# A change to a kernel

A Trainium2 kernel in Tile. Each change is traced through the code before it is run; then its result is given, and at the end why.

## The inputs

From the reference program:

~~~python
D_MODEL = 2048
BATCH = 1
SEQ = 256
DEPTH = 1
CHUNK = 64
N_MIXERS = 2
EPS = 1e-6
GLA_HEADS = 4
GLA_KEY_WIDTH = D_MODEL // 2
GLA_VAL_WIDTH = D_MODEL
GLA_DK = GLA_KEY_WIDTH // GLA_HEADS
GLA_DV = GLA_VAL_WIDTH // GLA_HEADS
GLA_GATE_RANK = 16
GLA_GATE_TEMP = 16.0
GLA_IN_WIDTH = 2 * GLA_KEY_WIDTH + 2 * GLA_VAL_WIDTH + GLA_GATE_RANK
S5_WIDTH = D_MODEL // 2
S5_GROUP = 16
S5_GROUPS = S5_WIDTH // S5_GROUP
S5_STATE = 64
S5_DT_MIN = 1e-3
S5_DT_MAX = 1e-1
S5_EIG_CLIP = -1e-4
MLP_HIDDEN = 4 * D_MODEL
N_HEADS = 8
HEAD_DIM = 128
ATTN_W = N_HEADS * HEAD_DIM
MOBA_BLOCK = 256
MOBA_TOPK = 3
MOBA_QCHUNK = 64
N_BUCKETS = 32
MAX_DISTANCE = 128
LRU_W = D_MODEL // 2
LRU_BLOCKS = 8
LRU_BW = LRU_W // LRU_BLOCKS
LRU_CONV = 4
LRU_C = 8.0
SC_W = D_MODEL // 2
SC_CONV = 3
D_FF = 4 * D_MODEL
N_BRANCH = 3
IN_SPLITS = (ATTN_W, ATTN_W, ATTN_W, LRU_W, LRU_W, SC_W, SC_W, SC_W, N_BRANCH * D_MODEL)
N_IN = sum(IN_SPLITS)
_drawn_inputs = setup_inputs
def setup_inputs(seed=0):
    out = dict(first_inputs(seed))
    for name, value in second_inputs(seed + 1).items():
        if name != "x":
            out[name + "_2"] = value
    return out
def setup_inputs(seed=0):
    import zlib
    import numpy as np
    out = dict(_drawn_inputs(seed))
    spreads = {}
    factors = {'gla_o_norm': 5.062,
     'mlp_norm': 2.989,
     'norm_mix_g_2': 2.793,
     'gate_b_2': 8.0,
     'rel_table_2': 6.578,
     'lru_ba_2': 64.0,
     'lru_bx_2': 28.693,
     'norm_mlp_g_2': 11.793,
     'final_g_2': 7.798,
     'lru_conv_b_2': 7.747}
    for name, (base, spread) in spreads.items():
        noise = np.random.default_rng([zlib.crc32(name.encode()), seed]).standard_normal(out[name].shape)
        drawn = base * np.exp(spread * noise) if base else spread * noise
        out[name] = __import__('jax').numpy.asarray(drawn.astype(out[name].dtype))
    for name, factor in factors.items():
        out[name] = (out[name] * factor).astype(out[name].dtype)
    return out
~~~

## The kernel

This version passes the check below. Parts that the changes do not touch are left out, as marked.

~~~python
import math
from contextlib import ExitStack
import numpy as np
import concourse.bass as bass
from concourse import mybir
from concourse.masks import make_identity
F32 = mybir.dt.float32
F32R = mybir.dt.float32r
AF = mybir.ActivationFunctionType
ALU = mybir.AluOpType
AX = mybir.AxisListType
D = 2048
S = 256
KB = 512
EPS = 1e-6
LOOK = 3
RAW = 3
BUDGET = 1
WARM = 8
NSLOT = 26
class Job:
    def __init__(self, w, kts, act, ev, key, need=None, pre=None, swap=False):
        self.w, self.kts, self.act, self.ev, self.key, self.swap = w, kts, act, ev, key, swap
        self.need = need or (lambda kt: ())
        self.pre = pre
def two_blocks(tc, A, out):
    nc = tc.nc
    es = ExitStack()
    with es:
        cp = es.enter_context(tc.tile_pool(name="cp", bufs=1))
        rawp = es.enter_context(tc.tile_pool(name="rawp", bufs=RAW))
        whp = es.enter_context(tc.tile_pool(name="whp", bufs=LOOK + 1))
        slp = es.enter_context(tc.tile_pool(name="slp", bufs=NSLOT))
        t2p = es.enter_context(tc.tile_pool(name="t2p", bufs=5))
        t1p = es.enter_context(tc.tile_pool(name="t1p", bufs=6))
        smp = es.enter_context(tc.tile_pool(name="smp", bufs=24))
        ps = es.enter_context(tc.tile_pool(name="ps", bufs=2, space=bass.MemoryType.PSUM))
        dr = es.enter_context(tc.tile_pool(name="dr", bufs=1, space=bass.MemoryType.DRAM))
        es.enter_context(tc.manual_schedule())
        V, ACT, PE, POOL = nc.vector, nc.scalar, nc.tensor, nc.gpsimd
        def slot(shape, dt=F32, name="s"):
            return slp.tile(shape, dt, name=name, tag="s")
        def t2(name="t2", shape=(128, 512)):
            return t2p.tile(list(shape), F32, name=name, tag="t2")
        def t1(name="t1"):
            return t1p.tile([128, 256], F32, name=name, tag="t1")
        def sm(n, name="sm"):
            return smp.tile([128, n], F32, name=name, tag="sm")
        def tpt(shape, name="tp"):
            return ps.tile(shape, F32, name=name, tag="tp", bufs=2)
        def flat(ap):
            return ap.rearrange("p a b -> p (a b)")
        active, gens = [], {}
        turn = {"now": None, "held": None}
        def start(key, gen):
            rec = [gen, None, False, key]
            gens[key] = rec
            active.append(rec)
            return rec
        def advance(rec):
            outer, turn["now"] = turn["now"], rec
            try:
                rec[1] = next(rec[0]) or 0
            except StopIteration:
                rec[2] = True
                active.remove(rec)
            turn["now"] = outer
        def done(key):
            return key in gens and gens[key][2]
        def tick():
            ready = []
            for rec in list(active):
                w = rec[1]
                if rec[2]:
                    continue
                if w is None:
                    advance(rec)
                elif isinstance(w, tuple):
                    if done(w):
                        ready.append(rec)
                elif w > 0:
                    rec[1] -= 1
                else:
                    ready.append(rec)
            for rec in ready[:BUDGET if len(active) < 5 else BUDGET + 1]:
                if not rec[2]:
                    advance(rec)
        def drain(key):
            rec = gens[key]
            while not rec[2]:
                if isinstance(rec[1], tuple):
                    drain(rec[1])
                advance(rec)
        xres = cp.tile([128, 2, D], F32, name="xres")
        cst = cp.tile([128, 128], F32, name="cst")
        ident = cst
        cols = cp.tile([128, 164], F32, name="cols")
        colA, colB = cols[:, 0:48], cols[:, 48:164]
        ones = cp.tile([128, 128], F32, name="ones")
        chm = cp.tile([128, 256], F32, name="chm")
        Dch = cp.tile([128, 8, 4], F32, name="Dch")
        hb2 = cp.tile([128, 16], F32, name="hb2")
        sp2 = cp.tile([128, 8], F32, name="sp2")
        offB = {n: sum(k for _, k in VEC_B[:i]) for i, (n, _) in enumerate(VEC_B)}
        def bc(n, kt):
            o = offB[n] + kt
            return colB[:, o:o + 1]
# ... lines 108 to 111 left out
        def plan():
            for j in jobs:
                first = len(halves)
                for g in range(0, len(j.kts), 4):
                    ks = j.kts[g:g + 4]
                    ci = len(chunks)
                    chunks.append((j, ks))
                    for h in range(0, 4, 2):
                        halves.append([j, ci, h, ks[h:h + 2], False, False])
                halves[first][4] = True
                halves[-1][5] = True
        def dma_chunk(pieces=1, between=None):
            ci = st["dma"]
# ... lines 125 to 128 left out
            raw = rawp.tile([128, 4, KB], F32, name="raw")
# ... lines 130 to 137 left out
        def split_half(hooks=(None, None)):
# ... lines 139 to 142 left out
            j, ci, h = halves[s][:3]
            while st["dma"] <= ci:
                dma_chunk()
            src = raws[ci][:, h:h + 2, :]
            wh = whp.tile([128, 2, KB], F32R, name="wh")
            wl = whp.tile([128, 2, KB], F32R, name="wl")
            whs[s] = (wh, wl)
            if ci == 0:
                for i in range(2):
# ... lines 152 to 154 left out
                    V.tensor_tensor(wl[:, i], src[:, i], wh[:, i].bitcast(F32), op=ALU.subtract)
            else:
                ACT.activation(flat(wh), flat(src), AF.Copy)
                V.tensor_tensor(flat(wl), flat(src), flat(wh.bitcast(F32)), op=ALU.subtract)
            if h == 2:
                del raws[ci]
                while st["dma"] < min(ci + RAW + 1, len(chunks)) and not st["hold"]:
                    dma_chunk()
        def mm(o, l, r, a, b):
            PE.matmul(o, l, r, start=a, stop=b)
        def swapped(s, acc, x, wh, wl, first, last):
            def long(n, i):
                mm(acc[n], wh[:, i, n * 128:(n + 1) * 128], flat(x[i]), first and i == 0, last and i == 1)
            def short(n, i):
                mm(acc[n][:, 0:256], wl[:, i, n * 128:(n + 1) * 128], x[i][:, 0, :], False, False)
# ... lines 170 to 172 left out
            elif first:
                order = [(f, n + m, i) for n in (0, 2) for f in (long, short) for m in range(2) for i in range(2)]
            else:
                order = [(f, n, i) for f in ((long, short) if s % 2 == 0 else (short, long)) for n, i in both]
            for f, n, i in order:
                f(n, i)
        def products(s, j, acc, x, wh, wl, first, last, toks=(0, 1)):
            if j.swap:
                swapped(s, acc, x, wh, wl, first, last)
            else:
                for i in range(2):
                    a, b = first and i == 0, last and i == 1
                    for t in toks:
                        xh = x[i][:, 0, t * 128:(t + 1) * 128]
                        xl = x[i][:, 1, t * 128:(t + 1) * 128]
                        mm(acc[t], xh, wh[:, i], a, False)
                        mm(acc[t], xh, wl[:, i], False, False)
                        mm(acc[t], xl, wh[:, i], False, b)
        def run():
            acc = None
            for s in range(len(halves)):
                j, ci, h, ks, is_first, is_last = halves[s]
                for k in ks:
                    for key in j.need(k):
                        drain(key)
                if is_first:
                    if j.pre:
                        j.pre()
                    acc = [ps.tile([128, KB], F32, name="acc", tag="acc", bufs=6) for _ in range(4 if j.swap else 2)]
                look = min(LOOK, 1 + s // 3)
                while st["split"] <= min(s + look, len(halves) - 1):
                    split_half()
                if s == len(halves) - 4:
                    for t in range(2):
                        j.ev.early(t)
                        for q in range(s, s + 4):
                            x = [j.act(k) for k in halves[q][3]]
                            if not halves[q][5]:
                                products(q, j, acc, x, *whs[q], False, q == s + 2, (t,))
                                continue
                            j.ev.most(acc, t)
                            wh, wl = whs[q]
                            for h in range(2):
                                c = slice(h * 256, (h + 1) * 256)
                                o = ps.tile([128, KB], F32, name="acc", tag="acc", bufs=6)[:, c]
                                products(q, j, [o, o], x, wh[:, :, c], wl[:, :, c], True, True, (t,))
                                j.ev.part(o, t, h)
                        j.ev.scale(t)
# ... lines 221 to 223 left out
                if is_last:
                    start(j.key, j.ev(acc))
                tick()
            while active:
                tick()
        def pair_transpose(src, pr, name="tp"):
            tp = tpt([128, 2, 256], name)
            for i in range(2):
                for t in range(2):
                    PE.transpose(tp[:, i, t * 128:(t + 1) * 128], src(t, 2 * pr + i), ident)
            return tp
        def act_tile(name):
            return slot([128, 2, 2, 256], F32R, name)
        def split_pair(dst, src, mul=None):
            h, l = dst[:, :, 0, :], dst[:, :, 1, :]
            if mul is None:
                ACT.activation(h, src, AF.Copy)
                V.tensor_tensor(l, src, h.bitcast(F32), op=ALU.subtract)
            else:
                ACT.activation(h, src, AF.Copy, scale=mul)
                V.scalar_tensor_tensor(l, src, mul, h.bitcast(F32), op0=ALU.mult, op1=ALU.subtract)
        def split_cols(dst, src, cols):
            for i in range(2):
                split_one(dst, src, i, cols[i])
        def split_one(dst, src, i, col):
            h, l = dst[:, i, 0, :], dst[:, i, 1, :]
            ACT.activation(h, src[:, i, :], AF.Copy, scale=col)
            V.scalar_tensor_tensor(l, src[:, i, :], col, h.bitcast(F32), op0=ALU.mult, op1=ALU.subtract)
        def split_any(d, src, pr, cols, mul):
            if cols is None:
                split_pair(d, src, mul)
            else:
                split_cols(d, src, cols[2 * pr:2 * pr + 2])
        def g_moves(full, turned):
            while turn["held"] is not None and turn["held"] is not turn["now"]:
                yield turn["held"][3]
            turn["held"] = turn["now"]
            blk = t2p.tile([128, 2, 4, 4, 32], F32, name="blk", tag="blk", bufs=1)
            for t in range(2):
                V.transpose(blk[:, t].rearrange("p f q c -> p (f q c)"), full(t))
            to = turned.rearrange("p f (t q c) -> p f t q c", t=2, q=4)
            fr = blk.rearrange("p t f q c -> p f t q c")
            for a in range(4):
                yield 0
                for z in range(4):
                    o, i = to[32 * z:32 * z + 32, :, :, a, :], fr[32 * a:32 * a + 32, :, :, z, :]
                    if z % 2:
                        ACT.activation(o, i, AF.Copy)
                    else:
                        V.tensor_copy(o, i)
            turn["held"] = None
        def g_turn(full, name, b, cols, mul, rest=1):
            turned = slot([128, 4, 256], F32, "turned")
            yield from g_moves(full, turned)
            for pr in range(2):
                if rest or not pr:
                    yield 0
                d = T[name, 2 * b + pr] = act_tile("a")
                split_any(d, turned[:, 2 * pr:2 * pr + 2, :], pr, cols, mul)
        def g_split(full, name, b, cols=None, mul=None):
            if b < (2 if name == "o1" else 3):
                yield from g_turn(full, name, b, cols, mul)
                return
            def src(t, i):
                return full(t)[:, i * 128:(i + 1) * 128]
# ... lines 289 to 291 left out
            for pr in range(2):
                d = T[name, 2 * b + pr] = act_tile("a")
                split_any(d, tps[pr], pr, cols, mul)
                if pr == 0:
                    yield 0
        def g_sum(acc, dst):
            for n in range(4):
                r = t1("right")
                ACT.activation(r, acc[n][:, 256:512], AF.Copy)
                V.tensor_tensor(dst[:, n, :], acc[n][:, 0:256], r, op=ALU.add)
        def g_rows_cols(acc, dst, cols=None):
            rows = []
            for t in range(2):
                y = t2("rows")
                if cols is None:
                    ACT.activation(y, acc[t], AF.Copy)
                elif t == 0:
                    ACT.activation(y, acc[t], AF.Copy, scale=cols[:, t:t + 1])
                else:
                    V.tensor_scalar(y, acc[t], cols[:, t:t + 1], None, op0=ALU.mult)
                rows.append(y)
            yield 0
            yield from g_moves(lambda t: rows[t], dst)
        def over4(ap):
            return ap[:, None, :].to_broadcast([128, 4, 256])
        def g_bcast(dst, cols):
            dgs = []
            for t in range(2):
                dg = t1("diag")[:, 0:128]
                V.tensor_scalar(dg, ident, cols[:, t:t + 1], None, op0=ALU.mult)
                dgs.append(dg)
            yield 1
            tp = tpt([128, 256], "rb")
            for t in range(2):
                mm(tp[:, t * 128:(t + 1) * 128], ones, dgs[t], True, True)
            yield 0
            V.tensor_copy(dst, tp)
# ... lines 329 to 341 left out
        def xblk(t, b):
            return xres[:, t, b * KB:(b + 1) * KB]
        def xsub(t, b, i):
            return xres[:, t, b * KB + i * 128:b * KB + (i + 1) * 128]
        def sumsq(ss, t, b):
            junk = t2("junk")
            ACT.activation(junk, xblk(t, b), AF.Square, accum_out=ss[:, t, b:b + 1])
        def total(dst, ss):
            V.tensor_reduce(dst, ss, axis=AX.X, op=ALU.add)
        T = {}
        def keep(name, n):
            T[name] = cp.tile([128, n], F32, name=name)
            return T[name]
        def stats(name):
            T[name] = cp.tile([128, 2, 4], F32, name=name)
            return T[name]
# ... lines 358 to 360 left out
        def load_x(b):
            nc.sync.dma_start(xres[:, :, b * KB:(b + 1) * KB], xd[:, :, b * KB:(b + 1) * KB])
        def load_xt(b, k0=0, k1=4, q=nc.sync):
            if b < 2 and k0 == 0:
                T["xt", b] = slot([128, 4, 256], F32, "xt")
            elif b >= 2:
                T["xt", b] = T["xt", b - 2]
            q.dma_start(T["xt", b][:, k0:k1, :], xtd[:, 4 * b + k0:4 * b + k1, :])
        def prep_xt(b):
            for pr in range(2):
                d = T["x1", 2 * b + pr] = act_tile("a")
                for i in range(2):
                    split_one(d, T["xt", b][:, 2 * pr:2 * pr + 2, :], i, colA[:, 4 * b + 2 * pr + i:4 * b + 2 * pr + i + 1])
                    yield 0
        def prep_x(name, b, cols):
            yield from g_split(lambda t: xblk(t, b), name, b, cols=cols)
        def acts(name):
            return lambda k: T[name, k // 2][:, k % 2]
        def x_need(name):
            return lambda k: ((name, k // 4),) if k >= 4 else ()
        rs1 = keep("rs1", 2)
        rs1h = keep("rs1h", 2)
        R1 = keep("R1", 256)
        R1q = keep("R1q", 256)
        def g_rs1():
# ... lines 386 to 398 left out
            V.tensor_scalar(rs1h, rs1, 0.5, None, op0=ALU.mult)
            yield from g_bcast(R1, rs1)
            V.tensor_scalar(R1q, R1, 1.0 / 16.0, None, op0=ALU.mult)
        def ev_q(hf):
            def f(acc):
                q = T["qT", hf] = slot([128, 4, 256], F32, "qT")
                if hf:
                    yield from g_rows_cols(acc, q)
                else:
                    g_sum(acc, q)
                yield ("rs1",)
                V.tensor_tensor(q, q, over4(R1q), op=ALU.mult)
            return f
        def pre_glow():
            wgl = T["wgl"] = t1p.tile([128, 16, 16], F32, name="wgl", tag="t1")
            wgu = T["wgu"] = slot([96, 1024], F32, "wgu")
            nc.sync.dma_start(wgl, w_in[:, 6144:6160].rearrange("(k p) n -> p k n", p=128))
            for i in range(6):
                nc.sync.dma_start(wgu[16 * i:16 * i + 16, :], A["gla_w_gate_up"][0])
            start(("glow",), g_glow())
        def g_glow():
# ... lines 420 to 446 left out
            E = T["E"] = [slot([128, 4, 256], F32, "E") for _ in range(2)]
            U = [slot([128, 4, 256], F32, "U") for _ in range(2)]
# ... lines 449 to 485 left out
            for hf in range(2):
                V.tensor_tensor(E[hf], E[hf], over4(R1), op=ALU.mult)
                yield 0
        def ev_k(hf):
            def f(acc):
                k = T["kT", hf] = slot([128, 4, 256], F32, "kT")
                yield from g_rows_cols(acc, k)
                yield ("glow",)
                V.tensor_tensor(k, k, T["E"][hf], op=ALU.mult)
            return f
        def ev_v(h):
            def f(acc):
                T["v", h] = slot([128, 2, KB], F32, "v")
                ACT.activation(T["v", h][:, 0, :], acc[0], AF.Copy, scale=rs1[:, 0:1])
                V.tensor_scalar(T["v", h][:, 1, :], acc[1], rs1[:, 1:2], None, op0=ALU.mult)
                start(("head", h), g_head(h))
                yield 0
            return f
        def g_head(h):
# ... lines 505 to 509 left out
            P = t2("P", (128, 384))
# ... lines 511 to 513 left out
            for c in (3, 2, 1, 0):
                r0 = 64 * (c % 2)
                base = 0 if c < 2 else 128
                o = sc[r0:r0 + 64, base + 64 * c:base + 256]
                for i in range(2):
                    mm(o, kT[:, k0 + i, 64 * c:64 * c + 64], qc[i][:, 64 * c:256], i == 0, i == 1)
                if c:
# ... lines 521 to 524 left out
                    qc = [nq[:, i, :] for i in range(2)]
                yield 1 if c else 0
            V.tensor_copy(P[0:64, 0:384], sc[0:64, 0:384])
            V.tensor_copy(P[64:128, 64:256], sc[64:128, 64:256])
# ... lines 529 to 534 left out
            for t in range(2):
                po = tpt([128, KB], "po")
                mm(po, P[:, t * 128:(t + 1) * 128], v[:, 0, :], True, t == 0)
                if t == 1:
                    mm(po, P[:, 256:384], v[:, 1, :], False, True)
                junk = t2("junk")
                ACT.activation(junk, po, AF.Square, accum_out=so[:, t:t + 1])
# ... lines 542 to 547 left out
        def ev_r(h):
            def f(acc):
                drain(("head", h))
                oh, cc = T["oh", h], T[f"cc{h}"]
                gt = []
                for t in range(2):
                    th = t2("th")
                    ACT.activation(th, acc[t], AF.Tanh, scale=rs1h[:, t:t + 1])
                    V.scalar_tensor_tensor(oh[:, t, :], th, 1.0, oh[:, t, :], op0=ALU.add, op1=ALU.mult)
                    V.scalar_tensor_tensor(oh[:, t, :], acc[t], cc[:, t:t + 1], oh[:, t, :], op0=ALU.mult, op1=ALU.mult)
                yield 1
                yield from g_split(lambda t: oh[:, t, :], "o1", h,
                                   cols=[bc("o_norm", i) for i in range(4)])
            return f
        def norm_tail(ss, n, name, cols):
            for t in range(2):
                sumsq(ss, t, n)
            yield 0
            yield from prep_x(name, n, cols)
        def finish_norm(key, ss, names):
            def g():
                tot = sm(2, "tot")
                total(tot, ss)
                rsqrt(names[0], tot, D, "n")
                V.tensor_tensor(names[1], names[0], names[0], op=ALU.mult)
                yield 0
            start(key, g())
        def ev_out1(n):
            def f(acc):
                for t in range(2):
                    V.tensor_tensor(xblk(t, n), acc[t], xblk(t, n), op=ALU.add)
                yield 0
                yield from norm_tail(T["ss2"], n, "x2", [bc("mlp_norm", 4 * n + i) for i in range(4)])
                if n == 3:
                    finish_norm("rs2", T["ss2"], (T["rs2"], T["rs2q"]))
            return f
        def job(w, c0, nk, act, ev, key, need=None, pre=None, swap=False):
            jobs.append(Job(w[:, c0:c0 + KB], list(range(nk)), act, ev, key, need, pre, swap))
        X1 = acts("x1")
        nx1 = x_need("x1")
        job(w_in, 0, 16, X1, ev_q(0), ("q", 0), nx1, swap=True)
        job(w_in, KB, 16, X1, ev_q(1), ("q", 1), pre=pre_glow)
        for hf in range(2):
            job(w_in, 1024 + hf * KB, 16, X1, ev_k(hf), ("k", hf))
        for h in range(4):
            job(w_in, 2048 + h * KB, 16, X1, ev_v(h), ("v", h))
        for h in range(4):
            job(w_in, 4096 + h * KB, 16, X1, ev_r(h), ("r", h))
        for n in range(4):
            job(A["gla_w_out"][0], n * KB, 16, acts("o1"), ev_out1(n), ("out1", n), lambda k: (("r", k // 4),))
        stats("ss2"), keep("rs2", 2), keep("rs2q", 2)
        def mlp(tag, w_up, w_down, xname, xkeys, rskey, rsq, ev_last):
            for hf in range(2):
                for jn in range(8):
                    def ev(acc, hf=hf, jn=jn):
                        ys = []
                        for t in range(2):
                            y = t2("up")
                            ACT.activation(y, acc[t], AF.Relu)
                            V.tensor_tensor(y, y, acc[t], op=ALU.mult)
                            ys.append(y)
                        yield 0
                        yield from g_turn(lambda t: ys[t], (tag, hf), jn, None, None, 0)
                    job(w_up, hf * 4096 + jn * KB, 16, acts(xname), ev, (tag + "up", hf, jn),
                        (lambda k: ((xkeys, k // 4),)) if hf == 0 and jn == 0 else None)
                for n in range(4):
                    def lhs(k, hf=hf):
                        return T[(tag, hf), k // 2][:, k % 2]
                    if hf == 0:
                        def ev(acc, n=n):
                            drain(rskey)
                            for t in range(2):
                                V.scalar_tensor_tensor(xblk(t, n), acc[t], rsq[:, t:t + 1], xblk(t, n), op0=ALU.mult, op1=ALU.add)
                            yield 0
                    else:
                        ev = ev_last(n)
                    job(w_down[hf * 4096:(hf + 1) * 4096, :], n * KB, 32, lhs, ev, (tag + "dn", hf, n),
                        (lambda k, hf=hf: ((tag + "up", hf, k // 4),)) if n == 0 else None,
                        pre=pre_dn.get((tag, hf, n)))
        def bcast(dst, ap, n):
            POOL.dma_start(dst, bass.AP(tensor=ap.tensor, offset=ap.offset, ap=[[0, 128], [1, n]]))
        pre_dn = {}
        def pre_fn():
            T["fn"] = [slot([128, 1024], F32, "fn") for _ in range(2)]
            for i in range(2):
                bcast(T["fn"][i], A["final_norm"][i * 1024:(i + 1) * 1024], 1024)
        pre_dn["m1", 1, 0] = pre_fn
        stats("ss3"), stats("ss4"), keep("r1", 2), keep("r12", 2), keep("r12s", 2), keep("r12q", 2)
        T["R12"] = R1
        def g_r12():
            tot, tot2, r2 = sm(2, "tot3"), sm(2, "tot4"), sm(2, "r2")
            r1 = T["r1"]
            total(tot, T["ss3"])
            total(tot2, T["ss4"])
            rsqrt(r1, tot, D, "r1")
            V.tensor_tensor(tot2, tot2, r1, op=ALU.mult)
            V.tensor_tensor(tot2, tot2, r1, op=ALU.mult)
            rsqrt(r2, tot2, D, "r2")
            V.tensor_tensor(T["r12"], r1, r2, op=ALU.mult)
            V.tensor_scalar(T["r12q"], T["r12"], float(128 ** -0.5), None, op0=ALU.mult)
            V.tensor_tensor(T["r12s"], T["r12"], T["r12"], op=ALU.mult)
            yield from g_bcast(T["R12"], T["r12"])
        def ev_last1(n):
            def f(acc):
                for t in range(2):
                    V.scalar_tensor_tensor(xblk(t, n), acc[t], T["rs2q"][:, t:t + 1], xblk(t, n), op0=ALU.mult, op1=ALU.add)
                for t in range(2):
                    sumsq(T["ss3"], t, n)
                    V.tensor_tensor(xblk(t, n), xblk(t, n), T["fn"][n // 2][:, (n % 2) * KB:(n % 2 + 1) * KB], op=ALU.mult)
                yield 0
                yield from norm_tail(T["ss4"], n, "x3", [bc("norm_mix", 4 * n + i) for i in range(4)])
                if n == 3:
                    start(("r12",), g_r12())
            return f
        mlp("m1", A["mlp_w_up"][0], A["mlp_w_down"][0], "x2", "out1", "rs2", T["rs2q"], ev_last1)
        w2 = A["w_in_2"][0]
        X3 = acts("x3")
        r12 = T["r12"]
        def scol(j, kt):
            o = 16 + 8 * j + kt
            return colA[:, o:o + 1]
        def rows_scaled(acc, name, dst=None):
            drain(("r12",))
            d = dst if dst is not None else slot([128, 2, KB], F32, name)
            for t in range(2):
                ACT.activation(d[:, t, :], acc[t], AF.Copy, scale=r12[:, t:t + 1])
            return d
        def ev_cols(name, scale):
            def f(acc):
                drain(("r12",))
                d = T[name] = slot([128, 4, 256], F32, "col")
                yield from g_rows_cols(acc, d, T[scale])
            return f
        def ev_sx(b):
            def f(acc):
                bs, cx = T["sb", b], T["sc", b]
                xs = slot([128, 4, 256], F32, "xs")
                g_sum(acc, xs)
                yield ("sc", b)
                yield ("sb", b)
                V.tensor_tensor(flat(cx), flat(cx), flat(xs), op=ALU.mult)
                yield 0
                for c in range(4):
                    kt = 4 * b + c
                    y, u = xs[:, c, :], cx[:, c, :]
                    V.tensor_scalar(y, u, scol(2, kt), None, op0=ALU.mult)
                    V.scalar_tensor_tensor(y[:, 1:], u[:, 0:255], scol(1, kt), y[:, 1:], op0=ALU.mult, op1=ALU.add)
                    V.scalar_tensor_tensor(y[:, 2:], u[:, 0:254], scol(0, kt), y[:, 2:], op0=ALU.mult, op1=ALU.add)
                    V.tensor_tensor(y, y, bs[:, c, :], op=ALU.mult)
                    yield 0
                for p in range(2):
                    d = T["yc", 2 * b + p] = act_tile("yc")
                    ACT.activation(d[:, :, 0, :], xs[:, 2 * p:2 * p + 2, :], AF.Copy)
                yield 0
                for p in range(2):
                    d = T["yc", 2 * b + p]
                    V.tensor_tensor(d[:, :, 1, :], xs[:, 2 * p:2 * p + 2, :], d[:, :, 0, :].bitcast(F32), op=ALU.subtract)
            return f
        def pre_lru():
            T["wa"] = slot([128, 8, 128], F32, "wa")
            T["wx"] = slot([128, 8, 128], F32, "wx")
            POOL.dma_start(T["wa"], A["lru_wa_2"][0].rearrange("g i j -> i g j"))
            POOL.dma_start(T["wx"], A["lru_wx_2"][0].rearrange("g i j -> i g j"))
        def g_lruconst():
            V.tensor_scalar(hb2[:, 0:8], colB[:, offB["ba"]:offB["ba"] + 8], 0.5, None, op0=ALU.mult)
            V.tensor_scalar(hb2[:, 8:16], colB[:, offB["bx"]:offB["bx"] + 8], 0.5, None, op0=ALU.mult)
            lam = colB[:, offB["lam"]:offB["lam"] + 8]
            e, s, q, p = sm(8, "le"), sm(8, "ls"), sm(8, "lq"), sm(8, "lp")
            ACT.activation(e, lam, AF.Abs)
            ACT.activation(e, e, AF.Exp, scale=-1.0)
            yield 0
            V.tensor_scalar(s, e, 2.0, None, op0=ALU.add)
            V.reciprocal(s, s)
            V.tensor_tensor(s, s, e, op=ALU.mult)
            V.tensor_tensor(q, s, s, op=ALU.mult)
            V.tensor_scalar(p, q, 2.0 / 17.0, 2.0 / 15.0, op0=ALU.mult, op1=ALU.add)
            for c in (13, 11, 9, 7, 5, 3, 1):
                V.tensor_tensor(p, p, q, op=ALU.mult)
                V.tensor_scalar(p, p, 2.0 / c, None, op0=ALU.add)
                if c % 4 == 1:
                    yield 0
            V.tensor_tensor(p, p, s, op=ALU.mult)
            V.tensor_scalar(q, lam, -1.0, 0.0, op0=ALU.mult, op1=ALU.max)
            V.tensor_tensor(p, p, q, op=ALU.add)
            V.tensor_scalar(sp2, p, 2.0, None, op0=ALU.mult)
            yield 0
        def ev_xr(b):
            def f(acc):
                xs = slot([128, 4, 256], F32, "xs")
                g_sum(acc, xs)
                yield ("r12",)
                V.tensor_tensor(xs, xs, over4(T["R12"]), op=ALU.mult)
                xc = T["xc", b] = slot([128, 4, 256], F32, "xc")
                for c in range(4):
                    kt = 4 * b + c
                    u, y = xs[:, c, :], xc[:, c, :]
                    V.tensor_scalar(y, u, bc("cw3", kt), bc("cb", kt), op0=ALU.mult, op1=ALU.add)
                    for d in (1, 2, 3):
                        V.scalar_tensor_tensor(y[:, d:], u[:, 0:256 - d], bc(f"cw{3 - d}", kt), y[:, d:],
                                               op0=ALU.mult, op1=ALU.add)
                    yield 0
                yield ("lc",)
                tq = T["tq", b] = slot([128, 4, 256], F32, "tq")
                iv = T["iv", b] = slot([128, 4, 256], F32, "iv")
                for c in range(4):
                    kt = 4 * b + c
                    g = tpt([128, 2, 256], "gate")
                    mm(g[:, 0, :], T["wa"][:, kt, :], xc[:, c, :], True, True)
                    mm(g[:, 1, :], T["wx"][:, kt, :], xc[:, c, :], True, True)
                    yield 0
                    tr, ti = t1("tr"), t1("ti")
                    ACT.activation(tr, g[:, 0, :], AF.Tanh, scale=0.5, bias=hb2[:, kt:kt + 1])
                    ACT.activation(ti, g[:, 1, :], AF.Tanh, scale=0.5, bias=hb2[:, 8 + kt:9 + kt])
                    ACT.activation(tq[:, c, :], tr, AF.Tanh, scale=sp2[:, kt:kt + 1], bias=sp2[:, kt:kt + 1])
                    yield 0
                    V.scalar_tensor_tensor(xc[:, c, :], ti, 1.0, xc[:, c, :], op0=ALU.add, op1=ALU.mult)
                    V.tensor_scalar(tr, tq[:, c, :], 1.0, None, op0=ALU.add)
                    V.reciprocal(iv[:, c, :], tr)
                    yield 0
                yield 0
                ACT.activation(flat(tq), flat(tq), AF.Sqrt)
                yield 0
                for c in range(4):
                    V.tensor_tensor(tq[:, c, :], tq[:, c, :], iv[:, c, :], op=ALU.mult)
                    V.tensor_tensor(tq[:, c, :], tq[:, c, :], xc[:, c, :], op=ALU.mult)
                    V.tensor_scalar(iv[:, c, :], iv[:, c, :], 2.0, -1.0, op0=ALU.mult, op1=ALU.add)
                    V.tensor_tensor_scan(xc[:, c, :], iv[:, c, :], tq[:, c, :], 0.0, op0=ALU.mult, op1=ALU.add)
                    yield 0
            return f
        def ev_gr(b):
            def f(acc):
                gs = slot([128, 4, 256], F32, "gs")
                g_sum(acc, gs)
                yield ("r12",)
                V.tensor_tensor(gs, gs, over4(T["R12"]), op=ALU.mult)
                yield 0
                th = slot([128, 4, 256], F32, "gth")
                ACT.activation(flat(th), flat(gs), AF.Square)
                yield 0
                V.tensor_scalar(flat(th), flat(th), 0.044715, 1.0, op0=ALU.mult, op1=ALU.add)
                V.tensor_tensor(flat(th), flat(th), flat(gs), op=ALU.mult)
                yield 0
                ACT.activation(flat(th), flat(th), AF.Tanh, scale=float(math.sqrt(2.0 / math.pi)))
                yield 0
                V.scalar_tensor_tensor(flat(gs), flat(th), 1.0, flat(gs), op0=ALU.add, op1=ALU.mult)
                yield ("xr", b)
                xc = T["xc", b]
                V.scalar_tensor_tensor(flat(gs), flat(gs), 0.5, flat(xc), op0=ALU.mult, op1=ALU.mult)
                yield 0
                for p in range(2):
                    d = T["yl", 2 * b + p] = act_tile("yl")
                    ACT.activation(d[:, :, 0, :], gs[:, 2 * p:2 * p + 2, :], AF.Copy)
                yield 0
                for p in range(2):
                    d = T["yl", 2 * b + p]
                    V.tensor_tensor(d[:, :, 1, :], gs[:, 2 * p:2 * p + 2, :], d[:, :, 0, :].bitcast(F32), op=ALU.subtract)
            return f
        def gate_jobs(w_o, gcol, gi, j, ylhs, yneed, first, last):
            key = (gi, j)
            def pre():
                T["gb", key] = t2p.tile([128, KB], F32, name="gb", tag="gb", bufs=2)
                bcast(T["gb", key], A["gate_b_2"][0, gcol + j * KB:gcol + (j + 1) * KB], KB)
            def ev_g(acc):
                drain(("r12",))
                th = []
                for t in range(2):
                    z = t2("gz")
                    V.scalar_tensor_tensor(z, acc[t], r12[:, t:t + 1], T["gb", key], op0=ALU.mult, op1=ALU.add)
                    th.append(z)
                T["th", key] = th
                yield 0
                for t in range(2):
                    ACT.activation(th[t], th[t], AF.Tanh, scale=0.5)
            def ev_y(acc):
                drain(("g", key))
                th = T["th", key]
                if first:
                    T["m", j] = slot([128, 2, KB], F32, "m")
                m = T["m", j]
                for t in range(2):
                    if first:
                        V.scalar_tensor_tensor(m[:, t, :], th[t], 1.0, acc[t], op0=ALU.add, op1=ALU.mult)
                    else:
                        V.scalar_tensor_tensor(th[t], th[t], 1.0, acc[t], op0=ALU.add, op1=ALU.mult)
                        V.tensor_tensor(m[:, t, :], m[:, t, :], th[t], op=ALU.add)
                if last:
                    yield 1
                    yield from g_split(lambda t: m[:, t, :], "mt", j, mul=0.5)
                else:
                    yield 0
            job(w2, 8192 + gcol + j * KB, 16, X3, ev_g, ("g", key), pre=pre)
            job(w_o, j * KB, 8, ylhs, ev_y, ("y", key), yneed)
        def pre_bias():
            rt = sm(8, "rt")[0:32, :]
# ... lines 842 to 844 left out
            def g():
                yield 2
                tb = tpt([128, 384], "tb")
                mm(tb[0:8, :], rt, oh, True, True)
                row = t2("brow", (8, 384))
                V.tensor_copy(row[:, 0:256], tb[0:8, 0:256])
                V.memset(row[:, 256:384], -3.0e38)
                scr = dr.tile([8, 384], F32, name="scr")
                scr2 = dr.tile([128, 3072], F32, name="scr2")
# ... lines 854 to 858 left out
        def pre_tz():
            drain(("bias",))
            T["tz"] = []
            scr = T["scr"]
            for p in range(4):
                z = slot([128, 2, 384], F32, "tz")
                o = scr.offset + 2 * p * 384
                POOL.dma_start(z[:, :, 0:128], bass.AP(tensor=scr.tensor, offset=o + 255, ap=[[3071, 128], [384, 2], [1, 128]]))
                POOL.dma_start(z[:, :, 128:384], bass.AP(tensor=scr.tensor, offset=o + 127, ap=[[3071, 128], [384, 2], [1, 256]]))
                T["tz"].append(z)
        def ev_av(b):
            def f(acc):
                v = rows_scaled(acc, "av")
                T["av", b] = v
                T["ya", 2 * b], T["ya", 2 * b + 1] = act_tile("ya"), act_tile("ya")
                for i in range(4):
                    start(("att", 4 * b + i), g_att(4 * b + i))
                yield 0
            return f
        def g_att(h):
# ... lines 879 to 886 left out
            s = tpt([128, KB], "as")
            mm(s[:, 0:128], qT[:, i, 0:128], kT[:, i, 0:128], True, True)
            mm(s[:, 128:384], qT[:, i, 128:256], kT[:, i, 0:256], True, True)
            yield 0
            p = t2("ap", (128, 384))
# ... lines 892 to 904 left out
                PE.transpose(tp[:, c * 128:(c + 1) * 128], p[:, (0, 128, 256)[c]:(128, 256, 384)[c]], ident)
            pt = t2("pt", (128, 384))
            yield 0
            ACT.activation(pt, tp, AF.Copy)
            yield 0
            o = tpt([128, 256], "ao")
            hs = slice(i * 128, (i + 1) * 128)
            mm(o[:, 0:256], v[:, 0, hs], pt[:, 0:256], True, False)
            mm(o[:, 128:256], v[:, 1, hs], pt[:, 256:384], False, True)
            yield 0
            ACT.activation(d[:, 0, :], o, AF.Copy)
            V.tensor_tensor(d[:, 1, :], o, d[:, 0, :].bitcast(F32), op=ALU.subtract)
        def need3(k):
            return (("m1dn", 1, k // 4),)
        for b in range(2):
            job(w2, 5120 + b * KB, 16, X3, ev_cols(("sb", b), "r12"), ("sb", b), need3 if b == 0 else None,
                pre=pre_bias if b == 0 else lambda: start(("lc",), g_lruconst()))
            job(w2, 6144 + b * KB, 16, X3, ev_cols(("sc", b), "r12s"), ("sc", b))
            job(w2, 7168 + b * KB, 16, X3, ev_sx(b), ("sx", b), pre=pre_lru if b else None, swap=True)
        for b in range(2):
            job(w2, 3072 + b * KB, 16, X3, ev_xr(b), ("xr", b), swap=True)
            job(w2, 4096 + b * KB, 16, X3, ev_gr(b), ("gr", b), swap=True)
        for j in range(4):
            gate_jobs(A["w_sc_o_2"][0], 4096, "c", j, acts("yc"), lambda k: (("sx", k // 4),), True, False)
        for b in range(2):
            job(w2, 0 + b * KB, 16, X3, ev_cols(("aq", b), "r12q"), ("aq", b), pre=pre_tz if b == 0 else None)
            job(w2, 1024 + b * KB, 16, X3, ev_cols(("ak", b), "r12"), ("ak", b))
            job(w2, 2048 + b * KB, 16, X3, ev_av(b), ("av", b))
        for j in range(4):
            gate_jobs(A["w_lru_o_2"][0], 2048, "b", j, acts("yl"), lambda k: (("xr", k // 4), ("gr", k // 4)), False, False)
        for j in range(4):
            gate_jobs(A["w_attn_o_2"][0], 0, "a", j, acts("ya"),
                      lambda k: (("av", k // 4), ("att", k)), False, True)
        stats("ss5"), keep("rs5", 2), keep("rs5q", 2)
        def ev_out2(n):
            def f(acc):
                for t in range(2):
                    V.scalar_tensor_tensor(xblk(t, n), xblk(t, n), T["r1"][:, t:t + 1], acc[t], op0=ALU.mult, op1=ALU.add)
                yield 0
                yield from norm_tail(T["ss5"], n, "x5", [bc("norm_mlp", 4 * n + i) for i in range(4)])
                if n == 3:
                    finish_norm("rs5", T["ss5"], (T["rs5"], T["rs5q"]))
            return f
        for n in range(4):
            job(A["w_out_2"][0], n * KB, 16, acts("mt"), ev_out2(n), ("out2", n), lambda k: (("y", ("a", k // 4)),))
        def pre_fg():
            T["fg"] = [slot([128, 1024], F32, "fg") for _ in range(2)]
            for i in range(2):
                bcast(T["fg"][i], A["final_g_2"][i * 1024:(i + 1) * 1024], 1024)
# ... lines 954 to 956 left out
        def ev_last2(n):
            def fgb():
                return T["fg"][n // 2][:, (n % 2) * KB:(n % 2 + 1) * KB]
            def add(acc, t):
                V.scalar_tensor_tensor(xblk(t, n), acc[t], T["rs5q"][:, t:t + 1], xblk(t, n), op0=ALU.mult, op1=ALU.add)
            def f(acc):
                for t in range(2):
                    add(acc, t)
                yield 0
                for t in range(2):
                    sumsq(T["ss6"], t, n)
                yield 0
                for t in range(2):
                    V.tensor_tensor(xblk(t, n), xblk(t, n), fgb(), op=ALU.mult)
            def early(t):
                pre = T["pre6", t] = sm(1, "pre6")
                total(pre, T["ss6"][:, t, 0:3])
                V.tensor_scalar(pre, pre, 1.0 / D, EPS, op0=ALU.mult, op1=ALU.add)
            def most(acc, t):
                V.scalar_tensor_tensor(xblk(t, n), acc[t], T["rs5q"][:, t:t + 1], xblk(t, n), op0=ALU.mult, op1=ALU.add)
            def part(o, t, h):
# ... lines 978 to 983 left out
                if h:
                    xg = T["xg", t] = t1("xg")
                    for i in range(2):
                        pre = T["pre6", t]
                        v = T["pre6", t] = sm(1, "v6")
                        V.scalar_tensor_tensor(v, T["sq6", t, i], 1.0 / D, pre, op0=ALU.mult, op1=ALU.add)
                        if i == 0:
                            V.tensor_tensor(xg, x, fgb()[:, 256:512], op=ALU.mult)
# ... lines 992 to 1013 left out
        ACT.activation(sp2[:, 0:1], ones[:, 0:1], AF.Copy)
        dma_chunk(4, between=lambda p: load_xt(0, p + 1, p + 2) if p in (1, 2) else None)
        load_xt(1, 0, 2)
        dma_chunk(2, between=lambda p: load_xt(1, 2, 4) if p == 0 else None)
        V.memset(chm, 1.0)
        V.memset(chm.rearrange("p (c s) -> p c s", s=64)[:, :, 0:1], 0.0)
        warm = tpt([128, 128], "warm")
        for i in range(WARM):
            mm(warm, ones, ones, True, True)
        for p in range(2):
            T["x1", p] = act_tile("a")
        def first(k):
            split_one(T["x1", k // 2], T["xt", 0][:, k - k % 2:k - k % 2 + 2, :], k % 2, colA[:, k:k + 1])
        st["hold"] = True
        split_half((lambda: first(0), lambda: first(1)))
        split_half((lambda: first(2), lambda: first(3)))
# ... lines 1030 to 1032 left out
        for b in range(1, 4):
            def late(b=b):
                if b > 1:
                    yield 2 * b - 3
                yield from prep_xt(b)
                if b == 1:
                    load_xt(3)
# ... lines 1040 to 1042 left out
_INS = ["x", "gla_norm", "gla_w_in", "gla_w_gate_up", "gla_b_gate", "gla_o_norm", "gla_w_out", "mlp_norm",
# ... lines 1044 to 1047 left out
VEC_B = [("mlp_norm", 16), ("o_norm", 4), ("norm_mix", 16), ("norm_mlp", 16), ("cw0", 8), ("cw1", 8), ("cw2", 8),
         ("cw3", 8), ("cb", 8), ("ba", 8), ("bx", 8), ("lam", 8)]
VECS = ["gla_norm", "sc_conv_w_2", "gla_b_gate", "mlp_norm", "gla_o_norm", "norm_mix_g_2", "norm_mlp_g_2",
        "lru_conv_w_2", "lru_conv_b_2", "lru_ba_2", "lru_bx_2", "lru_lambda_2"]
def laid_out(host):
    cols = [host[n].reshape(-1, 128).T for n in VECS]
    return {"x_t": np.ascontiguousarray(host["x"][0].T), "c_cols": np.ascontiguousarray(np.concatenate(cols, axis=1))}
def constants():
    onehot = np.zeros((32, 384), np.float32)
    for i in range(256):
        n = 255 - i
        b = n if n < 16 else min(31, 16 + int(math.log(n / 16) / math.log(8) * 16 + 1e-9))
        onehot[b, i] = 1.0
    return {"c_onehot": onehot}
def kernel(**inputs):
    import concourse.bacc as _bacc
    import concourse.tile as _tile
    from concourse.bass_utils import run_bass_kernel_spmd as _run
    nc = _bacc.Bacc("TRN2", target_bir_lowering=False, num_devices=1)
    arrays, aps = {}, {}
    host = {n: np.ascontiguousarray(inputs[n]) for n in _INS}
    host.update(laid_out(host))
    host.update(constants())
    host = {n: a for n, a in host.items() if n not in VECS}
    for n, a in host.items():
        arrays[f"in_{n}"] = a
        aps[n] = nc.dram_tensor(f"in_{n}", a.shape, mybir.dt.from_np(a.dtype), kind="ExternalInput").ap()
    out = nc.dram_tensor("out_0", (1, S, D), F32, kind="ExternalOutput").ap()
# ... lines 1076 to 1080 left out
~~~

## The check

Each version is built for the chip and then run in the instruction-level simulator with its race detector on. The run must end, and the outputs must be finite and agree with the reference within bounds. A version can fail by a data race, a semaphore race, a deadlock, NaN or inf, wrong values, a read of memory that it has not written, or a refusal by the build. The simulator fills memory that was never written with NaN and refuses most reads of bytes that still belong to an earlier tile. Tile gives a tile its slot at its first write; tiles of one tag take their slots in the order in which the code first writes them, while other ready work may be reordered; a deadlock over slots is found when the kernel is built.

## Change 1, to the kernel above

~~~diff
--- before.py
+++ after.py
@@ -65,7 +65,10 @@
                 rec[2] = True
                 active.remove(rec)
             turn["now"] = outer
+        MOVE = ("move",)
         def done(key):
+            if key == MOVE:
+                return turn["held"] is None
             return key in gens and gens[key][2]
         def tick():
             ready = []
@@ -86,6 +89,13 @@
                 if not rec[2]:
                     advance(rec)
         def drain(key):
+            if key == MOVE:
+                while turn["held"] is not None:
+                    r = turn["held"]
+                    if isinstance(r[1], tuple):
+                        drain(r[1])
+                    advance(r)
+                return
             rec = gens[key]
             while not rec[2]:
                 if isinstance(rec[1], tuple):
@@ -256,7 +266,7 @@
                 split_cols(d, src, cols[2 * pr:2 * pr + 2])
         def g_moves(full, turned):
             while turn["held"] is not None and turn["held"] is not turn["now"]:
-                yield turn["held"][3]
+                yield MOVE
             turn["held"] = turn["now"]
             blk = t2p.tile([128, 2, 4, 4, 32], F32, name="blk", tag="blk", bufs=1)
             for t in range(2):
@@ -633,7 +643,6 @@
                 bcast(T["fn"][i], A["final_norm"][i * 1024:(i + 1) * 1024], 1024)
         pre_dn["m1", 1, 0] = pre_fn
         stats("ss3"), stats("ss4"), keep("r1", 2), keep("r12", 2), keep("r12s", 2), keep("r12q", 2)
-        T["R12"] = R1
         def g_r12():
             tot, tot2, r2 = sm(2, "tot3"), sm(2, "tot4"), sm(2, "r2")
             r1 = T["r1"]
@@ -646,7 +655,7 @@
             V.tensor_tensor(T["r12"], r1, r2, op=ALU.mult)
             V.tensor_scalar(T["r12q"], T["r12"], float(128 ** -0.5), None, op0=ALU.mult)
             V.tensor_tensor(T["r12s"], T["r12"], T["r12"], op=ALU.mult)
-            yield from g_bcast(T["R12"], T["r12"])
+            yield from g_bcast(R1, T["r12"])
         def ev_last1(n):
             def f(acc):
                 for t in range(2):
@@ -682,7 +691,7 @@
             def f(acc):
                 bs, cx = T["sb", b], T["sc", b]
                 xs = slot([128, 4, 256], F32, "xs")
-                g_sum(acc, xs)
+                yield from g_rows_cols(acc, xs)
                 yield ("sc", b)
                 yield ("sb", b)
                 V.tensor_tensor(flat(cx), flat(cx), flat(xs), op=ALU.mult)
@@ -733,10 +742,10 @@
             yield 0
         def ev_xr(b):
             def f(acc):
+                drain(("r12",))
                 xs = slot([128, 4, 256], F32, "xs")
-                g_sum(acc, xs)
-                yield ("r12",)
-                V.tensor_tensor(xs, xs, over4(T["R12"]), op=ALU.mult)
+                yield from g_rows_cols(acc, xs, r12)
+                yield 0
                 xc = T["xc", b] = slot([128, 4, 256], F32, "xc")
                 for c in range(4):
                     kt = 4 * b + c
@@ -779,7 +788,7 @@
                 gs = slot([128, 4, 256], F32, "gs")
                 g_sum(acc, gs)
                 yield ("r12",)
-                V.tensor_tensor(gs, gs, over4(T["R12"]), op=ALU.mult)
+                V.tensor_tensor(gs, gs, over4(R1), op=ALU.mult)
                 yield 0
                 th = slot([128, 4, 256], F32, "gth")
                 ACT.activation(flat(th), flat(gs), AF.Square)
@@ -920,9 +929,9 @@
             job(w2, 5120 + b * KB, 16, X3, ev_cols(("sb", b), "r12"), ("sb", b), need3 if b == 0 else None,
                 pre=pre_bias if b == 0 else lambda: start(("lc",), g_lruconst()))
             job(w2, 6144 + b * KB, 16, X3, ev_cols(("sc", b), "r12s"), ("sc", b))
-            job(w2, 7168 + b * KB, 16, X3, ev_sx(b), ("sx", b), pre=pre_lru if b else None, swap=True)
+            job(w2, 7168 + b * KB, 16, X3, ev_sx(b), ("sx", b), pre=pre_lru if b else None)
         for b in range(2):
-            job(w2, 3072 + b * KB, 16, X3, ev_xr(b), ("xr", b), swap=True)
+            job(w2, 3072 + b * KB, 16, X3, ev_xr(b), ("xr", b))
             job(w2, 4096 + b * KB, 16, X3, ev_gr(b), ("gr", b), swap=True)
         for j in range(4):
             gate_jobs(A["w_sc_o_2"][0], 4096, "c", j, acts("yc"), lambda k: (("sx", k // 4),), True, False)
~~~

### Trace

1. The diff, hunk by hunk.
- Hunk 1: adds the key `MOVE = ("move",)`; `done(MOVE)` is `turn["held"] is None`. Python scheduling only.
- Hunk 2: `drain(MOVE)` advances the holder until `turn["held"]` clears.
- Hunk 3: a waiter in `g_moves` yields `MOVE` in place of the holder's key; this moves the point where the next `blk` (tag `blk`, bufs=1) is taken.
- Hunks 4, 5, 8: the alias `T["R12"]` is dropped; `g_r12` writes `R1`, `ev_gr` reads `R1`.
- Hunk 6: `ev_sx` fills `xs` [128,4,256] (tag `s`) through `g_rows_cols`: two more `t2` tiles, `blk`, no `t1`.
- Hunk 7: `ev_xr` does the same with `cols=r12` after `drain(("r12",))`; the multiply by `R12` goes.
- Hunk 9: `sx` and `xr` jobs lose `swap=True`: 2 `acc` tiles in place of 4.

2. Alias. `T["R12"] = R1` named the same tile, so `g_bcast(R1, T["r12"])` and `over4(R1)` touch the same bytes. The printed readers were `g_r12`, `ev_xr`, `ev_gr`; all three are edited. `ev_gr` still has `yield ("r12",)` before its read. `g_att` is partly left out; its printed lines do not use the name.

3. Layout. Does `g_rows_cols` give the layout that `g_sum` gave? Unswapped, `mm(acc[t], xh, wh[:, i], ...)` puts tokens t·128.. on partitions and 512 channels on columns. `V.transpose` turns 32×32 blocks, as the Trainium skill's page "VectorE: DVE Perf Modes" states: `blk[32a+j, t, f, z, i] = full(t)[32a+i, 128f+32z+j]`. The copy sends it to `to[32z+j, f, t, a, i]`: partition 32z+j is the channel inside group f, column 128t+32a+i the token. Trip a=0,z=0 moves tokens 0..31 and 128..159 of channels 0..31; a=3,z=3 moves tokens 96..127 and 224..255 of channels 96..127. All 16 pieces cover `xs` fully. Swapped, `acc[n]` held channels 128n.. by tokens, so `dst[:, n, :]` equals `dst[:, f, :]`. The products wh·xh, wl·xh, wh·xl are the same three in both forms.

4. Scale. In `ev_xr`, `scale=cols[:, 0:1]` on ACT and `tensor_scalar` with `cols[:, 1:2]` on V scale token rows by `r12` [128,2], the value that `R12` broadcast along columns. Each has one PSUM input and an SBUF pointer scalar, which is legal. `r12` is written by `V.tensor_tensor(T["r12"], r1, r2, ...)`, traced earlier because of `drain(("r12",))`. The key exists: `ev_cols` of `sb0` drained it six jobs before. `ev_sx` passes no `cols` and had no scale before; `r12s` on `sc` carries both factors.

5. PSUM. `acc` has bufs=6 plus `tp` 2, 8 banks, unchanged. Use order now: sb0 2, sc0 2, sx0 2, sb1 2, sc1 2, sx1 2, xr0 2, gr0 4, xr1 2, gr1 4. An `ev` starts at `is_last` with `rec[1]` None and is advanced in that same `tick()`; both reads of `acc[t]` stand before the first `yield 0` of `g_rows_cols`. So every bank is read before the next job's matmuls are traced, and gr0's 4 tiles fit beside xr0's 2.

6. The turn. Can a waiter on `MOVE` hang the Python scheduler? A holder yields only 0 between `turn["held"] = turn["now"]` and `turn["held"] = None`, so `drain(MOVE)` ends after at most 4 advances. It never advances the running generator: between set and clear the holder calls no `drain`. When two waiters become ready in one tick, the first takes the turn and the second re-tests the `while` and yields `MOVE` again. The new key is needed: a holder such as `sx0` may next wait on `("sc", b)`, and a wait on the whole holder could close a cycle. With `MOVE` it does not. `blk` is allocated only after the previous holder's 16 copies are traced, so bufs=1 has its readers ahead of the next write.

7. Tag `t2`, 5 slots. Do rows tiles pile up? A job of 16 k-tiles has 8 halves, so 8 ticks. A `g_rows_cols` needs the first advance, one for the transposes (which release `rows`), and 4 for copies: 6 advances. BUDGET is 1, or 2 with five active, and older records go first. sb0 fits its 8 ticks, beside the short `bias` generator (partly left out). At sb1, `lc` starts through `pre`: yields at the Exp, at c=13, 9, 5, 1, and the end, about 7 advances, taking most of sb1's ticks unless sx0 is older. sx0 is older: it needs 6 advances plus 2 for its keys, then 1+4+1+1, about 15, against about 9 before.

8. Backlog by hand. Tick 0 is the end of sx0. Ticks 1–8 (job sb1): sx0 transposes at 1, copies to 5, passes its keys at 6–7, conv from 8; `lc` gets only its first advance. Tick 8: sb1 writes 2 rows. Ticks 9–14 finish sx0; ticks 15–16 go to `lc`. Tick 16: sc1 writes 2 rows, 4 `t2` live, with sb1's transposes not yet traced. Active: lc, sb1, sc1, so budget 1. `lc` needs 5 more advances, ticks 17–21. Tick 22: sb1 transposes and releases 2. Tick 23: sb1 a=0 copies. Tick 24: sx1 writes 2 rows: sc1's 2 plus these make 4. It fits within 5.

9. Further. In tick 24 sb1 advances again; it ends at tick 26. Tick 27: sc1 transposes, leaving sx1's 2; sc1 ends at 31. Tick 32: xr0 writes 2 rows first (the None advance runs in the loop), 4 live, then sx1 transposes. sx1 needs about 14 advances, ticks 32–45. Tick 40: gr0 starts, using `t1` only. Tick 46: xr0 transposes. Tick 48: xr1 writes 2 rows; live 2. The peak stays 4. The margin at tick 24 is two ticks: a delay of three from earlier leftovers would give 6 live.

10. Leftovers before tick 0. Tick −16 is sb0's end; its `drain(("r12",))` finishes r12, and `need3` drained m1dn. `bias` started at −24 with `yield 2`; its printed part runs within sb0. sb0 takes −15..−11, sc0 −7..−3, so nothing is pending at 0. Step 8's count of sx0: tick 5 copies a=3 and yields `("sc",0)`; 6 yields `("sb",0)`; 7 multiply; 8–11 conv; 12 ACT; 13 end. That is one tick earlier than in step 8, widening the margin to three.

11. After tick 48. The gate jobs add `gz` tiles at tick 64 (2 tiles, held to `ev_y` at 68, which drains `g`). `yneed` drains sx. xr0 runs 46–50 moves, then about 23 more advances; with xr0, gr0, xr1, gr1 active and g at 64, budget 2 begins there. gr0 waits on `("xr",0)` after 5 advances, so xr1's rows may stay held to about tick 70: 2 rows plus 2 `gz` is 4, released at 68 before the next pair at 76. Within 5.

12. Tag `s`, 26 slots. Allocations are the same in number; `xs` is first written later, and backlog shifts releases by some ticks. Live near tick 70: x3 8, yc 4, wa/wx 2, xs0, xc0, tq0, iv0, gs0, gth, gs1, m 1–2, then xr1's four: about 24 at most; the aq/tz jobs begin at tick 104, by when budget 2 has cleared most of it. First-write order follows code order per tile.

13. Forecast. No race, wrong value or unwritten read was found: layout and scale match. The riskiest item is slot pressure on `t2` from the new rows tiles, closed at a peak of 4 of 5 by the `V.transpose` in `g_moves` releasing sb1's rows before sx1 writes; tag `s` is second. The version is expected to pass, with a slot deadlock as the residual risk.

Verdict before the run: it passes the check (chance of passing: 72 in 100).

### Result

The version passed the check.

## Why change 1 passed

A near version deadlocked:

~~~text
DeadlockException: Deadlock detected!
Tile gb_10613 (needed by I-10614, InstDMACopy from kernel.py::638) is waiting for a slot of tag 'gb' (without tag= or offset=, a tile's tag is its name) of pool 't2p' (bufs=2); all of that tag's slots are held by gb_10097, gb_10363.
Tile gz_10259 (needed by I-10260, InstTensorScalarPtr from kernel.py::823) is waiting for a slot of tag 't2' of pool 't2p' (bufs=5); all of that tag's slots are held by gz_10257, rows_10090, rows_10092, rows_9702, rows_9704.
[cut]
~~~

From that version to this one:

~~~diff
--- before.py
+++ after.py
@@ -743,8 +743,8 @@
         def ev_xr(b):
             def f(acc):
+                drain(("r12",))
                 xs = slot([128, 4, 256], F32, "xs")
-                g_sum(acc, xs)
-                yield ("r12",)
-                V.tensor_tensor(xs, xs, over4(R1), op=ALU.mult)
+                yield from g_rows_cols(acc, xs, r12)
+                yield 0
                 xc = T["xc", b] = slot([128, 4, 256], F32, "xc")
                 for c in range(4):
@@ -786,7 +786,8 @@
         def ev_gr(b):
             def f(acc):
-                drain(("r12",))
                 gs = slot([128, 4, 256], F32, "gs")
-                yield from g_rows_cols(acc, gs, r12)
+                g_sum(acc, gs)
+                yield ("r12",)
+                V.tensor_tensor(gs, gs, over4(R1), op=ALU.mult)
                 yield 0
                 th = slot([128, 4, 256], F32, "gth")
@@ -931,6 +932,6 @@
             job(w2, 7168 + b * KB, 16, X3, ev_sx(b), ("sx", b), pre=pre_lru if b else None)
         for b in range(2):
-            job(w2, 3072 + b * KB, 16, X3, ev_xr(b), ("xr", b), swap=True)
-            job(w2, 4096 + b * KB, 16, X3, ev_gr(b), ("gr", b))
+            job(w2, 3072 + b * KB, 16, X3, ev_xr(b), ("xr", b))
+            job(w2, 4096 + b * KB, 16, X3, ev_gr(b), ("gr", b), swap=True)
         for j in range(4):
             gate_jobs(A["w_sc_o_2"][0], 4096, "c", j, acts("yc"), lambda k: (("sx", k // 4),), True, False)
~~~

The weak place is tag `t2` (`bufs=5`). Each job that loses `swap=True` writes two `t2("rows")` tiles in `g_rows_cols` on its first advance. It holds them until its `V.transpose` in `g_moves` is traced, and `tick()` serves older generators first. With every engine's order fixed by `tc.manual_schedule()`, a tile whose first write finds every slot held by tiles that only later-written instructions on the same engine can release deadlocks the build.

Counting ticks from the end of `sx0`, the passing version has rows from `xr0` (written at tick 32, transposed near 43) and `xr1` (written at 48, transposed near 69). The first `gz` pair comes at 64 and meets only the two rows of `xr1`, so the hand count peaks at 4. Its `gr` jobs keep `swap=True` and `g_sum`, which use `t1` and add no rows.

In the near version `xr` is swapped and `ev_gr` calls `g_rows_cols(acc, gs, r12)`. `gr0` (tick 40) and `gr1` (tick 56) queue behind the long `ev_xr` generators, which never wait for the turn. The message shows the result: rows_9702, rows_9704, rows_10090, rows_10092 and gz_10257 fill five slots, and gz_10259 is the sixth. The message does not name the jobs, but the tick count does. After `sx1` transposes near tick 30 only `gr0` and `gr1` write rows, and `xr0` takes the single advance of each tick from 43 to 63, so neither has transposed when `ev_g` writes its pair at 64. The `gb` wait follows, because `ev_g` reads `T["gb", key]`. The build gave no program, so nothing reached a chip.

The trace in hindsight. Steps 7 to 11 decided it, by counting live `t2` tiles against 5. Step 11's count holds: the gate record is the fifth at tick 64, so budget 2 begins there, `ev_y` releases the `gz` pair at 68, `gr0` parks on `("xr", 0)` at 68 and `xr1` transposes at 69. Step 8's "ticks 9–14" was corrected in step 10. Step 7's "about 15" is 14. Step 8's "5 more advances" for `lc` is 4, and step 9's "about 14 advances" for `sx1` is 13 from its transposes on. So `sb1` transposes at 20, not 22, `sx1` at 30, which leaves 2 live and not 4 at tick 32, and `xr0` at 43, not at 46 as steps 9 and 11 have it. Step 9's "a delay of three" is false on its own count: a new record advances first in `tick()`, so a delay of two, to tick 24, would already give 6 live. Step 10's margin of three comes out right, but from tick 20: ticks 21 to 23 are spare. Steps 10 and 12 rested on left-out lines and an estimate, and the tiles that step 12 lists add up to 26 or 27, not 24, though `xs0` is released before tick 70. The pass settles the doubts on `t2` and `s` for this build.

To carry over. When a change makes an evacuation take tiles of a small tag at once and release them only at a later advance of a budgeted scheduler, count the live tiles of that tag tick by tick. Carry the count up to the next user of the tag, including the older generators that delay the release.
